# A change to a kernel

A Trainium2 kernel in Tile. Each change is traced through the code before it is run; then its result is given, and at the end why.

## The inputs

From the reference program:

~~~python
D_MODEL = 1024
BATCH = 1
SEQ = 256
DEPTH = 2
DEC_BATCH = 8
DEC_SEQ = 4
PAST_LEN = 2048
PAGE_SIZE = 128
CHUNK = 64
BR_W = D_MODEL // 2
N_BRANCH = 3
M_HEADS = 4
M_HD = BR_W // M_HEADS
M_W = M_HEADS * M_HD
G_HEADS = 4
G_DK = BR_W // (2 * G_HEADS)
G_DV = BR_W // G_HEADS
G_KW = G_HEADS * G_DK
G_VW = G_HEADS * G_DV
G_RANK = 16
G_TAU = 16.0
S_HD = 64
S_HEADS = BR_W // S_HD
S_W = S_HEADS * S_HD
S_GROUPS = 2
S_HG = S_HEADS // S_GROUPS
S_STATE = 64
S_CONV = 4
S_XBC = S_W + 2 * S_GROUPS * S_STATE
P_HEADS = 8
P_NKEYS = 128
P_EXPERTS = P_NKEYS * P_NKEYS
P_QDIM = 256
P_HALF = P_QDIM // 2
P_TOPK = 16
P_BLOCK = 128
DN_ALPHA = (2.0 * DEPTH) ** 0.25
DN_BETA = (8.0 * DEPTH) ** -0.25
EPS = 1e-5
IN_SIZES = (M_W, M_W, M_W, M_W, M_HEADS, M_HEADS,
            G_KW, G_KW, G_VW, G_VW, G_RANK,
            S_W, S_XBC, S_HEADS,
            N_BRANCH * D_MODEL)
IN_W = sum(IN_SIZES)
kernel_name = 'hybrid_mlstm_gla_ssd_peer_step'
~~~

The reference program's inputs, by name, type and shape:

~~~text
x_prompt: float32 [1, 256, 1024]
x_sample: float32 [8, 4, 1024]
state_mlstm_C: float32 [2, 8, 4, 128, 128]
state_mlstm_n: float32 [2, 8, 4, 128]
state_mlstm_m: float32 [2, 8, 4]
state_gla_S: float32 [2, 8, 4, 64, 128]
state_ssm_h: float32 [2, 8, 8, 64, 64]
state_conv: float32 [2, 8, 3, 768]
w_in: float32 [2, 1024, 7968]
m_i_bias: float32 [2, 4]
m_f_bias: float32 [2, 4]
m_norm: float32 [2, 512]
g_a_up: float32 [2, 16, 256]
g_a_bias: float32 [2, 256]
g_norm: float32 [2, 512]
s_conv_w: float32 [2, 4, 768]
s_conv_b: float32 [2, 768]
s_dt_bias: float32 [2, 8]
s_A_log: float32 [2, 8]
s_D: float32 [2, 8]
s_norm: float32 [2, 512]
w_branch: float32 [2, 3, 512, 1024]
w_out: float32 [2, 1024, 1024]
ln1_g: float32 [2, 1024]
ln1_b: float32 [2, 1024]
p_wq: float32 [2, 1024, 2048]
p_keys: float32 [2, 8, 2, 128, 128]
p_u: float32 [2, 16384, 1024]
p_v: float32 [2, 16384, 1024]
ln2_g: float32 [2, 1024]
ln2_b: float32 [2, 1024]
~~~

## The kernel

This version passes the check below. Parts that the changes do not touch are left out, as marked.

~~~python
import math
from contextlib import ExitStack
import concourse.bass as bass
import concourse.tile as tile
from concourse import mybir
F32 = mybir.dt.float32
F32R = mybir.dt.float32r
BF16 = mybir.dt.bfloat16
I32 = mybir.dt.int32
U8 = mybir.dt.uint8
U32 = mybir.dt.uint32
AF = mybir.ActivationFunctionType
OP = mybir.AluOpType
AX = mybir.AxisListType
PSUM = bass.MemoryType.PSUM
DEPTH = 2
T = 288
TP = 256
SEGS = ((0, 128), (128, 128), (256, 32))
NEG = -1.0e30
ALPHA = (2.0 * DEPTH) ** 0.25
# ... lines 22 to 32 stand in the diff
for _name, _w in (("zb", 1), ("mn", 4), ("gn", 4), ("sn", 4), ("sd", 4), ("gab", 2), ("cw", 24), ("cb", 6),
                  ("l1g", 8), ("l1b", 8), ("l2g", 8), ("l2b", 8), ("alog", 1)):
    PC[_name] = _n
    _n += _w
NPC = _n
C_SMALL, C_XBC, C_MQ, C_MK, C_MV, C_GQK, C_GV, C_SZ, C_MO, C_GR, C_GATE = 0, 1, 7, 11, 15, 19, 23, 27, 31, 35, 39
NCT = 63
BRANCHES = (2, 0, 1)
def bc(ap, shape):
    return ap.to_broadcast(shape)
class Kernel:
    def __init__(self, tc, I, O, stop=None, dbg=None):
        self.tc, self.nc, self.I, self.O, self.stop, self.dbg = tc, tc.nc, I, O, stop, dbg
        nc = self.nc
        self.pe, self.ve, self.ac, self.gp, self.sy = nc.tensor, nc.vector, nc.scalar, nc.gpsimd, nc.sync
    def dump(self, name, ap):
        if self.dbg is not None and name in self.dbg:
            self.sy.dma_start(self.dbg[name], ap)
    def ps_pj(self, name):
        return self.psum.tile([128, 512], F32, tag="pj", name=name, bufs=2)
    def ps_rc(self, name):
        return self.psum.tile([128, 512], F32, tag="rc", name=name, bufs=6)
    def build(self):
        tc = self.tc
        with ExitStack() as ctx:
            self.cpool = ctx.enter_context(tc.tile_pool(name="const", bufs=1))
            self.stream = ctx.enter_context(tc.tile_pool(name="stream", bufs=2))
            self.keep = ctx.enter_context(tc.tile_pool(name="keep", bufs=1))
# ... lines 61 to 66 stand in the diff
            for L in range(DEPTH):
                self.L = L
                self.layer()
                if self.stop is not None and self.stop[1] == L:
                    return
            for k in range(8):
                self.sy.dma_start(self.O["y"][:, k], self.xT[:, k])
    def constants(self):
        ve, gp = self.ve, self.gp
# ... lines 76 to 79 left out
        def temp(shape, dt, name):
            return self.ctmp.tile(shape, dt, name=name)
        jp = temp([128, 128], I32, "jp")
        gp.iota(jp, pattern=[[1, 128]], base=0, channel_multiplier=-1)
        ident = const([128, 128], F32, "ident")
        ve.tensor_scalar(ident, jp, 0.0, None, op0=OP.is_equal)
        negm = const([128, 128], F32, "negm")
        ve.tensor_scalar(negm, jp, 0.0, NEG, op0=OP.is_lt, op1=OP.mult)
# ... lines 88 to 101 left out
    def constants2(self):
        ve, gp, ident, negm = self.ve, self.gp, self.ident, self.negm
        def temp(shape, dt, name):
# ... lines 105 to 113 left out
        gp.iota(tj, pattern=[[1, 128]], base=0, channel_multiplier=0)
        si = temp([128, 1], I32, "si")
        gp.iota(si, pattern=[[0, 1]], base=0, channel_multiplier=1)
# ... lines 117 to 120 left out
        ve.tensor_scalar(ts, si, 2, None, op0=OP.logical_shift_right)
        ve.tensor_copy(tf, ts)
        bm8 = self.bm8
        ve.tensor_scalar(bm8, tj[:, :8], tf, None, op0=OP.is_equal)
        ve.tensor_scalar(ti, tj, 2, None, op0=OP.logical_shift_right)
        ve.tensor_scalar(ta, ti, tf, NEG, op0=OP.not_equal, op1=OP.mult)
# ... lines 127 to 132 left out
        iota = self.iota
# ... lines 134 to 138 left out
        ve.tensor_scalar(aident, ident, ALPHA, None, op0=OP.mult)
        sel32 = self.sel32
        ve.tensor_copy(tf, si)
        ve.tensor_scalar(ta, tj, tf, None, op0=OP.subtract)
        ve.tensor_copy(ti, ta)
        ve.tensor_scalar(ti, ti, 31, None, op0=OP.bitwise_and)
# ... lines 145 to 147 left out
        for l in range(7):
# ... lines 149 to 151 left out
            ve.tensor_scalar(ta, ti, tf, 1.0, op0=OP.subtract, op1=OP.is_equal)
# ... lines 153 to 155 left out
    def split(self, r, hi, lo):
        self.ac.activation(hi, r, AF.Copy)
        self.ve.tensor_tensor(lo, r, hi.bitcast(F32), op=OP.subtract)
    def load(self, src):
        r = self.stream.tile([128, 4, 128], F32, tag="raw", name="raw", bufs=NRAW)
        self.sy.dma_start(r, src)
        return r
    def hilo(self, r):
        hi, lo = (self.stream.tile([128, 4, 128], F32R, tag=t, name=t, bufs=NHI) for t in ("hi", "lo"))
# ... lines 165 to 171 stand in the diff
            self.pe.matmul(ps, wh, xh, start=(k == 0), stop=False)
            self.pe.matmul(ps, wh, xl, start=False, stop=False)
            self.pe.matmul(ps, wl, xh, start=False, stop=(k == n - 1))
    def proj(self, src, name, n=T):
        w = self.weights(src)
        ps = self.ps_pj(name)[:, :n]
        self.mm3(ps, [(w[k // 4][0][:, k % 4], w[k // 4][1][:, k % 4], self.xh[:, k, :n], self.xl[:, k, :n])
                      for k in range(8)])
        return ps
    def pc(self, name, i=0, lo=0, hi=128):
        return self.par[lo:hi, PC[name] + i:PC[name] + i + 1]
    def layer(self):
        tc, L, I = self.tc, self.L, self.I
        self.par = self.keep.tile([128, NPC], F32, tag="par", name="par")
        self.sy.dma_start(self.par, I["par"][L])
        self.xh = self.keep.tile([128, 8, T], F32R, tag="xh", name="xh")
        self.xl = self.keep.tile([128, 8, T], F32R, tag="xl", name="xl")
        with tc.tile_pool(name="mix", bufs=1) as self.mx:
# ... lines 190 to 194 left out
    def add(self, src, operands, dones):
        self.jobs += [(src[:, 4 * i:4 * i + 4], operands[i], dones[i]) for i in range(2)]
    def add_x(self, src, xh, xl, done):
        self.add(src, [[(xh[:, 4 * i + k], xl[:, 4 * i + k]) for k in range(4)] for i in range(2)], (None, done))
    def add_z(self, j, done):
# ... lines 200 to 206 stand in the diff
                yield 0
            self.loaded = min(k + NRAW + NHI - 1, len(self.jobs))
            self.loaded += self.loaded % 2
            for i in range(k, self.loaded):
                if i not in raws:
                    raws[i] = self.load(self.jobs[i][0])
                if i < k + NHI and i not in parts:
                    parts[i] = self.hilo(raws[i])
            hi, lo = parts.pop(k)
            _, operands, done = self.jobs[k]
            first = ps is None
            if first:
                ps = self.ps_pj("pz")[:, :T]
            for m, (xh, xl) in enumerate(operands):
                last = m == 3 and done is not None
                self.pe.matmul(ps, hi[:, m], xh, start=(first and m == 0), stop=False)
                yield 1
                self.pe.matmul(ps, hi[:, m], xl, start=False, stop=False)
                yield 1
                self.pe.matmul(ps, lo[:, m], xh, start=False, stop=last)
                if last:
                    done(ps)
                    ps = None
                yield 1
# ... lines 231 to 236 stand in the diff
                return False
        return True
    def until(self, job):
        while not (job() if callable(job) else self.fed >= job):
            assert self.pump(1)
    def all_gates(self, n):
        return all((n, o) in self.gates for o in range(8))
    def exp_ln(self):
        self.ac.add_instruction(mybir.InstLoadActFuncSet(name=self.nc.get_next_instruction_name(), act_func_set_id=6))
    def z4(self, name, dt=F32, tag=None):
        return self.mx.tile([128, 4, T], dt, tag=tag or name, name=name)
    def w2(self, name, n=128):
        if n == 128:
            return self.mx.tile([128, 512], F32, tag="w2", name=name, bufs=NW2)
        return self.mx.tile([128, 128], F32, tag="w5", name=name, bufs=8)
# ... lines 252 to 255 left out
    def row(self, name, p):
        return self.mx.tile([p, T], F32, tag="row", name=name, bufs=NROW)
    def mixers(self):
        ve, ac, pe, L, I, mx = self.ve, self.ac, self.pe, self.L, self.I, self.mx
        self.jobs, self.fed = [], 0
        self.feeder = self.feed()
        NXP = 3 + TP + 56
        xp = []
        for half in range(2):
            t = mx.tile([128, 3, NXP], F32, tag=f"mixed{half}", name=f"xp{half}")
            ve.memset(t[:, :, 0:3], 0.0)
            xp += [t[:, i] for i in range(3)]
        self.xp, self.xps = xp, [a[:, 259:].rearrange("p (b r) -> p b r", r=7) for a in xp]
        cst = mx.tile([128, 6, 8, 3], F32, tag="cst", name="cst")
        self.gp.dma_start(cst, I["conv"][L])
        self.xs = [mx.tile([128, T], F32, tag="xs", name="xs", bufs=5) for _ in range(4)]
        self.bcs = mx.tile([128, 2, T], F32, tag="bc", name="bcs")
        self.late = None
        for c in range(6):
            self.add_z(C_XBC + c, lambda ps, c=c: self.convolve(ps, c))
        self.ss = mx.tile([128, 4, T], F32, tag="sg4", name="ss", bufs=2)
        for i in range(4):
            self.add_z(C_SZ + i, lambda ps, i=i: self.silu(ps, self.ss[:, i]))
        self.add_z(C_SMALL, self.rows)
        self.q, self.k, self.v = self.z4("mq"), self.z4("mk"), self.z4("mv")
        for base, dst, scale in ((C_MQ, self.q, 128 ** -0.5), (C_MK, self.k, 1.0), (C_MV, self.v, 1.0)):
            for h in range(4):
                self.add_z(base + h, lambda ps, d=dst[:, h], s=scale: ac.activation(d, ps, AF.Copy, scale=s))
        self.gqk, self.gv = self.z4("gqk"), self.z4("gv")
        for i in range(4):
            self.add_z(C_GQK + i, lambda ps, i=i: ac.activation(self.gqk[:, i], ps, AF.Copy,
# ... lines 287 to 297 stand in the diff
        for k in range(8):
            self.split(self.xT[:, k], self.xh[:, k], self.xl[:, k])
            if k == 5:
                for c in range(6):
                    ve.tensor_copy(self.xps[c][:, :, 0:3], cst[:, c])
            self.pump(3)
        self.until(10)
        if L == 0:
            consts = self.constants2()
            next(consts)
        self.pump(4)
        self.exp_ln()
        self.until(11)
        gens = self.gens = [self.ssd()]
        if L == 0:
            gens.append(consts)
        more = [(23, self.mlstm), (31, self.gla)]
        while gens or more:
            if more and self.fed >= more[0][0]:
                gens.append(more.pop(0)[1]())
            for g in list(gens):
                if next(g, 0) == 0:
                    gens.remove(g)
                self.pump(RATE[min(len(gens), 3)])
        self.merge()
    def add_gates(self, i, j):
        for i in range(i, j):
            n, o = divmod(i, 8)
            def done(ps, n=n, o=o):
# ... lines 327 to 334 stand in the diff
    def gate_r(self, ps, i):
# ... lines 336 to 345 stand in the diff
        waiting = self.jobs[self.loaded:]
        del self.jobs[self.loaded:]
        x = [(hi[:, k], lo[k]) for k in range(4)]
        for o2 in range(4):
            self.add(self.I["wbr"][self.L, 4 * n + o2], [x, x],
                     [lambda ps, o=2 * o2 + e: self.mix(ps, n, o) for e in range(2)])
        self.jobs += waiting
        self.queued.append(n)
    def mix(self, ps, n, o):
        ve, mo, g = self.ve, self.mixed[o // 4][:, o % 4], self.gates[n, o]
        if n == 0:
# ... lines 357 to 363 stand in the diff
        ac.activation(z0, ps, AF.Identity, bias=self.pc("zb"))
        u0 = self.row("u0", 128)
        ac.activation(u0, z0, AF.Abs)
        ac.activation(u0, u0, AF.Exp, scale=-1.0)
        ac.activation(u0, u0, AF.Ln, bias=1.0)
        self.li = self.row("li", 4)
        ve.tensor_copy(self.li, z0[0:4])
        self.lf = self.row("lf", 4)
        ve.scalar_tensor_tensor(self.lf, z0[32:36], 0.0, u0[32:36], op0=OP.min, op1=OP.subtract)
        self.dt = self.row("dt", 8)
        ve.scalar_tensor_tensor(self.dt, z0[64:72], 0.0, u0[64:72], op0=OP.max, op1=OP.add)
# ... lines 375 to 390 stand in the diff
            ex = self.row("cvx", 128)
            ac.activation(ex, cv, AF.Sigmoid)
            ve.tensor_tensor(self.xs[c] if c < 4 else self.bcs[:, c - 4], cv, ex, op=OP.mult)
        self.late = late
# ... lines 395 to 406 stand in the diff
        acol = mx.tile([8, 1], F32, tag="acol", name="acol")
        ac.activation(acol, self.pc("alog", 0, 0, 8), AF.Exp)
        rs = mx.tile([128, T], F32, tag="rs", name="rs", bufs=2)
        ve.memset(rs, 0.0)
        ve.tensor_copy(rs[0:8], dt)
        da = self.row("da", 8)
        ve.tensor_scalar(da, dt, acol, -1.0, op0=OP.mult, op1=OP.mult)
        lam = self.row("lam", 8)
        ve.tensor_tensor_scan(lam, self.rm[:8], da, 0.0, op0=OP.mult, op1=OP.add)
        ve.tensor_scalar(rs[32:40], lam, -1.0, None, op0=OP.mult)
        dl = self.row("dl", 8)
        for c0, c in ((0, 128), (TP, 4)):
            c1 = TP if c0 == 0 else T
            v = lam[:, c0:c1].rearrange("p (n t) -> p n t", t=c)
            ve.tensor_tensor(dl[:, c0:c1].rearrange("p (n t) -> p n t", t=c),
                             bc(v[:, :, c - 1:c], [8, (c1 - c0) // c, c]), v, op=OP.subtract)
        ac.activation(rs[64:72], dl, AF.Exp)
        hP = mx.tile([128, 4, 64], F32, tag="hP", name="hP")
        ys = act4
        yield 1
        for sg, (c0, n) in enumerate(SEGS):
# ... lines 428 to 433 stand in the diff
            px = self.ps_rc("px")
            for i in range(4):
                pe.transpose(px[:n, i * 128:(i + 1) * 128], act4[i][:, cols], self.ident)
            col = mx.tile([128, 128], F32, tag="col", name="col", bufs=3)
            ve.tensor_copy(col[:n], pt[:n, :128])
            pb = self.ps_rc("pb")
            pe.transpose(pb[:n, :128], act2[:, 0, cols], self.ident)
            hd = lambda a: a[:n].rearrange("p (h d) -> p h d", d=64)
            xdt = self.w2("xdt")
            ve.tensor_tensor(hd(xdt), hd(px), bc(col[:n, 0:8].unsqueeze(2), [n, 8, 64]), op=OP.mult)
            xw = self.w2("xw")
            ve.tensor_tensor(hd(xw), hd(xdt), bc(col[:n, 64:72].unsqueeze(2), [n, 8, 64]), op=OP.mult)
            if smp:
# ... lines 447 to 456 left out
            for g in range(2):
# ... lines 458 to 461 left out
                wg = r4(self.w2(f"w{g}", n))
# ... lines 463 to 481 left out
            py = [self.ps_rc(f"py{g}")[:, :2 * n].rearrange("p (i t) -> p i t", t=n) for g in range(2)]
            for i in range(4):
                g = i // 2
                for h2 in range(2):
                    h = 2 * i + h2
                    h4 = h - 4 * g
                    po = py[g][64 * h2:64 * h2 + 64, i % 2]
# ... lines 489 to 492 left out
                                  start=False, stop=True, skip_group_check=True)
                    elif sg == 2:
                        for b in range(8):
# ... lines 496 to 505 stand in the diff
                for g in range(2):
                    pe.matmul(ph[g * 64:(g + 1) * 64], bt[:n, g * 64:(g + 1) * 64],
                              xw[:n, g * 256:(g + 1) * 256], start=True, stop=True)
                if sg == 0:
                    ac.activation(hP, ph, AF.Copy)
                else:
                    ve.tensor_tensor(hP, hP, bc(el[:, :, n - 1:n], [128, 4, 64]), op=OP.mult)
                    ve.tensor_tensor(hP, hP, ph, op=OP.add)
                    gp.dma_start(O["ph"][L], hP)
# ... lines 515 to 530 left out
        for i in range(4):
            ve.tensor_tensor(ys[i], ys[i], self.ss[:, i], op=OP.mult)
            sq = self.row("sqs", 128)
            ac.activation(sq, ys[i], AF.Square)
            yield 1
            pe.matmul(pr[i // 2], self.ones, sq, start=(i % 2 == 0), stop=(i % 2 == 1))
        for g in range(2):
            rstd = self.row("rss", 128)
            self.rsqrt(rstd, pr[g], 256, lambda: self.row("nt", 128))
            for i in (2 * g, 2 * g + 1):
                ve.scalar_tensor_tensor(ys[i], ys[i], self.pc("sn", i), rstd, op0=OP.mult, op1=OP.mult)
        self.until(lambda: self.all_gates(0))
        yield 1
        for i in range(4):
            self.dump(f"brs{L}_{i}", ys[i])
        self.sigmoids()
        self.exp_ln()
        hi, lo = self.z4("bsh", F32R), []
        for i in range(4):
            lo.append(mx.tile([128, T], F32R, tag="xs", name="bsl", bufs=5))
            self.split(ys[i], hi[:, i], lo[i])
        yield 1
        self.branch(0, hi, lo)
        self.add_gates(NGATE, 8 + NGATE)
    def mlstm(self):
        ve, ac, gp, pe, L, I, O, mx = self.ve, self.ac, self.gp, self.pe, self.L, self.I, self.O, self.mx
        q, k, v = self.q, self.k, self.v
        nS = mx.tile([128, 4, 8], F32, tag="nS", name="nS")
        gp.dma_start(nS, I["n"][L])
        mS = mx.tile([4, 8], F32, tag="mS", name="mS")
        gp.dma_start(mS, I["m"][L])
        li, lf = self.li, self.lf
        b = self.row("b", 4)
        ve.tensor_tensor_scan(b, self.rm[:4], lf, 0.0, op0=OP.mult, op1=OP.add)
        c = li
        ve.tensor_tensor(c, li, b, op=OP.subtract)
# ... lines 567 to 569 left out
        M = lf
        ve.tensor_tensor_scan(M, self.rb, c, 0.0, op0=OP.add, op1=OP.max)
# ... lines 572 to 581 left out
        ve.tensor_tensor(m, b, M, op=OP.add)
        ex = mx.tile([4, 2 * T + 10], F32, tag="ex", name="ex")
        for s, (c0, n, kk) in enumerate(((0, 128, 1), (128, 128, 1), (256, 4, 8))):
            vw = lambda a, o=0: a[:, o + c0:o + c0 + n * kk].rearrange("p (b t) -> p b t", t=n)
            prev = mp[:, s:s + kk]
            last = vw(M)[:, :, n - 1:n]
# ... lines 588 to 594 left out
        mo = mx.tile([4, 9], F32, tag="mo", name="mo")
# ... lines 596 to 608 left out
        hm = q
        for sg, (c0, n) in enumerate(SEGS):
            cols = slice(c0, c0 + n)
            smp = sg == 2
# ... lines 613 to 615 left out
            if smp:
                CS = {}
                def load(u):
                    h, bh = divmod(u, 2)
                    CS[u] = self.st2("CS", [128, 4, 128], I["C"][L][:, h, 4 * bh:4 * bh + 4])
                def mask(u):
                    h, bh = divmod(u, 2)
                    vm = self.w2("vm").rearrange("p (b d) -> p b d", d=128)
                    gp.tensor_tensor(vm[:32], bc(wv[:32, None, h * 128:(h + 1) * 128], [32, 4, 128]),
                                     bc(self.bm8[:32, 4 * bh:4 * bh + 4].unsqueeze(2), [32, 4, 128]), op=OP.mult)
                    return vm
# ... lines 627 to 632 left out
            wg = col[:n, 32:36]
            pv = self.ps_rc("pv")
            for h in range(4):
                pe.transpose(pv[:n, h * 128:(h + 1) * 128], v[:, h, cols], self.ident)
            vt = self.w2("vt")
            ac.activation(vt[:n], pv[:n], AF.Copy)
            wv = self.w2("wv")
            ve.tensor_tensor(hd(wv), hd(pv), bc(wg.unsqueeze(2), [n, 4, 128]), op=OP.mult)
            pk = self.ps_rc("pk")
            for h in range(4):
                pe.transpose(pk[:n, h * 128:(h + 1) * 128], k[:, h, cols], self.ident)
# ... lines 644 to 649 stand in the diff
            St = r4(self.w2("St", n))
            ve.tensor_tensor(St[:n], pd[:n], bc((self.negs if smp else self.negm)[:n, None, :n], [n, 4, n]), op=OP.add)
            for h in range(4):
                ac.activation(St[:n, h], St[:n, h], AF.Exp, bias=col[:n, h:h + 1])
            pm = r4(self.ps_rc("pm"))
            for h in range(4):
                pe.matmul(pm[:, h], sel(h), m[:, cols], start=True, stop=True)
            den = r4(self.w2("den", n))
            ac.activation(den, pm, AF.Exp, scale=-1.0)
            if sg:
                pe_ = r4(self.ps_rc("pein"))
                for h in range(4):
                    pe.matmul(pe_[:, h], sel(h), ex[:, cols], start=True, stop=True)
# ... lines 663 to 680 left out
            pe.matmul(pdn, self.ones[:n], flat(St)[:n], start=True, stop=(sg == 0))
            if sg:
                pe.matmul(pdn, self.ones, flat(qn), start=False, stop=True)
            denf = flat(den)
            sqd = self.w2("dabs", n)[:, :N4]
            ac.activation(sqd, pdn, AF.Abs)
            ve.tensor_tensor(denf, sqd, denf, op=OP.max)
            ve.reciprocal(denf, denf)
            if smp:
# ... lines 690 to 698 stand in the diff
                          skip_group_check=True)
                if sg == 1:
                    pe.matmul(pn[:, h], CP[:, h], qe[:, h], start=False, stop=True, skip_group_check=True)
                elif smp:
                    pe.matmul(pn_[:, h], kt[:32, h * 128:(h + 1) * 128], wgm[:, h], start=True, stop=True)
            if smp:
                yield 1
                for u in range(8):
                    h, bh = divmod(u, 2)
                    if u + 2 < 8:
                        load(u + 2)
# ... lines 710 to 716 left out
                    if u < 7:
                        vm = mask(u + 1)
# ... lines 719 to 729 left out
            if not smp:
# ... lines 731 to 740 left out
                else:
# ... lines 742 to 745 left out
                    gp.dma_start(O["pC"][L], CP)
                    gp.dma_start(O["pn"][L], nP)
            pmu = self.ps_rc("pmu")[:, :N4]
            pe.matmul(pmu, self.ones, hr, start=True, stop=True)
            ve.scalar_tensor_tensor(hr, pmu, -1.0 / 128, hr, op0=OP.mult, op1=OP.add)
            sq = self.w2("sq", n)[:, :N4]
            ac.activation(sq, hr, AF.Square)
            yield 1
            pvar = self.ps_rc("pvar")[:, :N4]
            pe.matmul(pvar, self.ones, sq, start=True, stop=True)
            rstd = self.w2("rstd", n)[:, :N4]
            self.rsqrt(rstd, pvar, 128, lambda: self.w2("nt", n)[:, :N4])
# ... lines 758 to 772 stand in the diff
    def gla(self):
        ve, ac, gp, pe, L, I, O, mx = self.ve, self.ac, self.gp, self.pe, self.L, self.I, self.O, self.mx
        gau = mx.tile([16, 256], F32, tag="gau", name="gau")
        gp.dma_start(gau, I["gau"][L])
        s2 = lambda name: mx.tile([128, 2, T], F32, tag="s2", name=name, bufs=NS2)
        lam = s2("lam")
        for hp in range(2):
            ps = self.ps_rc("pla")[:, :T]
            pe.matmul(ps, gau[:, hp * 128:(hp + 1) * 128], self.ga, start=True, stop=True)
            x = self.row("lax", 128)
            ac.activation(x, ps, AF.Identity, bias=self.pc("gab", hp))
            u = self.row("lau", 128)
# ... lines 785 to 794 left out
        att.append(mx.tile([32, 4, 32], F32, tag="att2", name="att2"))
# ... lines 796 to 808 left out
        for l in range(7):
            B = 1 << l
            nt = T if l < 2 else TP
# ... lines 812 to 828 left out
        ac.activation(QE, lam, AF.Exp, scale=TAU)
# ... lines 830 to 833 left out
        ve.tensor_tensor(QE, QE, q, op=OP.mult)
# ... lines 835 to 837 left out
        ac.activation(KE, KE, AF.Exp, scale=TAU)
        ve.tensor_tensor(KE, KE, k, op=OP.mult)
        yield 1
        SP = mx.tile([128, 2, 128], F32, tag="SP", name="SP")
        hg = v
        for sg, (c0, n) in enumerate(SEGS):
            cols = slice(c0, c0 + n)
            smp = sg == 2
            r4 = lambda a: a[:, :4 * n].rearrange("p (h t) -> p h t", t=n)
            if smp:
                SS = {}
                def load(u):
                    hp, bh = divmod(u, 2)
                    SS[u] = self.st2("SS", [128, 4, 128], I["S"][L][:, hp, 4 * bh:4 * bh + 4])
                def mask(h, bh):
                    vm = self.w2("vm").rearrange("p (b d) -> p b d", d=128)
                    gp.tensor_tensor(vm[:32], bc(vt[:32, None, h * 128:(h + 1) * 128], [32, 4, 128]),
                                     bc(self.bm8[:32, 4 * bh:4 * bh + 4].unsqueeze(2), [32, 4, 128]), op=OP.mult)
                    return vm
# ... lines 857 to 863 left out
            pk = self.ps_rc("pk")
# ... lines 865 to 899 left out
            sq = r4(self.w2("sq", n))
# ... lines 901 to 903 left out
            if not smp:
# ... lines 905 to 910 left out
                else:
                    for hp in range(2):
                        ve.scalar_tensor_tensor(SP[:, hp], SP[:, hp], elc[:, hp:hp + 1], pst[:, hp],
                                                op0=OP.mult, op1=OP.add)
                    gp.dma_start(O["pS"][L], SP)
            pr = self.ps_rc("pr")[:, :4 * n]
            pe.matmul(pr, self.ones, sq.rearrange("p h t -> p (h t)"), start=True, stop=True)
            rstd = self.w2("rstd", n)[:, :4 * n]
            self.rsqrt(rstd, pr, 128, lambda: self.w2("nt", n)[:, :4 * n])
            for h2 in range(2):
                ve.tensor_tensor(hg[:, h2::2, cols], po2[h2], r4(rstd)[:, h2::2], op=OP.mult)
            yield 1
        self.dump(f"hg{L}", hg)
        while 1 not in self.queued:
# ... lines 925 to 941 stand in the diff
            self.late = None
# ... lines 943 to 996 stand in the diff
            with tc.tile_pool(name="wa", bufs=1) as wa:
                self.WA = wa.tile([128, J1, TP], F32, name="WA")
                self.alloc_picks()
                self.jdone = self.tdone = 0
                with tc.tile_pool(name="tk", bufs=1) as self.tk:
                    for _ in self.routing():
                        if _ and self.jdone < J1:
                            self.u_tile()
                with tc.tile_pool(name="wb", bufs=1) as wb:
                    self.WB = wb.tile([128, 128 - J1, TP], F32, name="WB")
                    j0 = self.jdone
                    while self.tdone < TP or self.jdone < 128:
# ... lines 1009 to 1013 left out
            with tc.tile_pool(name="n2", bufs=1) as self.n2:
                self.finish()
    def alloc_picks(self):
        pk = self.pk
        self.pi = pk.tile([128, TP], F32, name="pi")
        self.pj = pk.tile([128, TP], F32, name="pj")
        self.pg = pk.tile([128, TP], F32, name="pg")
# ... lines 1021 to 1023 left out
        self.sd = pk.tile([128, 32], F32, name="sd")
    def slot(self, j):
        return self.WA[:, j] if j < J1 else self.WB[:, j - J1]
    def routing(self):
        ve, ac, sy, pe, L, I, tk = self.ve, self.ac, self.sy, self.pe, self.L, self.I, self.tk
# ... lines 1029 to 1137 left out
    def u_tile(self):
        ac, j, t = self.ac, self.jdone, self.tdone
        self.jdone += 1
        ps = self.proj(self.I["ut"][self.L, j], "pu", TP)
        w = self.slot(j)
        if t < TP:
            ac.activation(w[:, t:], ps[:, t:], AF.Gelu)
        if t:
            ge = self.pk.tile([128, TP], F32, tag="wl", name="ge", bufs=2)
            ac.activation(ge[:, :t], ps[:, :t], AF.Gelu)
            self.ve.tensor_tensor(w[:, :t], w[:, :t], ge[:, :t], op=OP.mult)
    def gates4(self):
        ve, ac, pe, gp, pk = self.ve, self.ac, self.pe, self.gp, self.pk
        t0, jd = self.tdone, self.jdone
        self.tdone += 4
# ... lines 1153 to 1162 stand in the diff
        for W, a, b in ((self.WA, 0, J1), (self.WB, J1, 128)):
            m = min(max(jd, a), b)
            if m > a:
                ve.tensor_tensor(W[:, :m - a, tt], W[:, :m - a, tt], pt[:, a:m], op=OP.mult)
            if m < b:
                ac.activation(W[:, m - a:, tt], pt[:, m:b], AF.Copy)
    def experts(self):
        ve, ac, sy, pe, gp, L, I, pk = self.ve, self.ac, self.sy, self.pe, self.gp, self.L, self.I, self.pk
# ... lines 1171 to 1189 left out
        for _ in work:
            pass
    def sample_experts(self):
        ve, ac, sy, pe, gp, L, I, pk = self.ve, self.ac, self.sy, self.pe, self.gp, self.L, self.I, self.pk
        buf = self.keep.tile([128, 2, 1024], F32, tag="xh", name="gbuf")
        rep = self.keep.tile([128, 2, 1024], F32, tag="xl", name="rep")
# ... lines 1196 to 1215 left out
        ve.tensor_tensor(self.sd, self.sd, self.sg, op=OP.mult)
# ... lines 1217 to 1226 left out
    def finish(self):
        ve, ac, sy, pe, L, I, n2, xT = self.ve, self.ac, self.sy, self.pe, self.L, self.I, self.n2, self.xT
        for g in range(3):
# ... lines 1230 to 1247 left out
            self.rsqrt(rs[:n], mv[:n, 1:2], 1, lambda: n2.tile([128, 1], F32, tag="nt", name="nt", bufs=4)[:n], n)
# ... lines 1249 to 1252 left out
            for d in range(2):
# ... lines 1254 to 1257 left out
                for k in range(4):
                    kk = 4 * d + k
                    ac.activation(xT[:, kk, c0:c0 + n], p[:, k * n:(k + 1) * n], AF.Identity,
                                  bias=self.pc("l2b", kk), scale=self.pc("l2g", kk))
        self.dump(f"x{L}", xT)
def _layout(a):
# ... lines 1264 to 1289 left out
    out["wout"] = tiles(a["w_out"])
    out["wq"] = tiles(a["p_wq"])
# ... lines 1292 to 1299 left out
    cols = lambda v: v.reshape(DEPTH, -1, 128).transpose(0, 2, 1)
# ... lines 1301 to 1332 left out
    return tuple(c(t) for t in (
        y[:TP].reshape(1, TP, 1024), y[TP:].reshape(8, 4, 1024),
        o["pC"].transpose(0, 2, 3, 1)[:, None], o["pn"].transpose(0, 2, 1)[:, None], o["pm"].transpose(0, 2, 1),
        gS(o["pS"], 1), gh(o["ph"], 1), o["pconv"].transpose(0, 3, 2, 1).reshape(DEPTH, 1, 3, 768),
        o["sC"].transpose(0, 3, 2, 4, 1), o["sn"].transpose(0, 3, 2, 1), o["sm"].transpose(0, 2, 1),
        gS(o["sS"], 8), gh(o["sh"], 8), o["sconv"].transpose(0, 3, 4, 2, 1).reshape(DEPTH, 8, 3, 768)))
def kernel(**inputs):
# ... lines 1340 to 1344 left out
    feed, I, O = {}, {}, {}
    for name, a in arrays.items():
        feed["in_" + name] = a
        I[name] = nc.dram_tensor("in_" + name, a.shape, mybir.dt.from_np(a.dtype), kind="ExternalInput").ap()
    for name, shape in _OUTS.items():
        O[name] = nc.dram_tensor("out_" + name, shape, F32, kind="ExternalOutput").ap()
# ... lines 1351 to 1355 left out
~~~

## The check

Each version is built for the chip and then run in the instruction-level simulator with its race detector on. The run must end, and the outputs must be finite and agree with the reference within bounds. A version can fail by a data race, a semaphore race, a deadlock, NaN or inf, wrong values, a read of memory that it has not written, or a refusal by the build. The simulator fills memory that was never written with NaN and refuses most reads of bytes that still belong to an earlier tile. Tile gives a tile its slot at its first write; tiles of one tag take their slots in the order in which the code first writes them, while other ready work may be reordered; a deadlock over slots is found when the kernel is built.

## Change 1, to the kernel above

~~~diff
--- before.py
+++ after.py
@@ -22,11 +22,14 @@
 EPS = 1e-5
 J1 = 108
 NGATE = 12
-NW2 = 12
-NROW = 9
+NW2 = 10
+NROW = 6
 NS2 = 4
-NST = 8
+NST = 6
 NRAW, NHI = 5, 4
+SIGP = 4
+NMIX = 3
+NOI, NOJ = 6, 6
 RATE = (24, 30, 18, 7)
 PC = {}
 _n = 0
@@ -61,6 +64,7 @@
             self.psum = ctx.enter_context(tc.tile_pool(name="psum", bufs=1, space=PSUM))
             with tc.tile_pool(name="ctmp", bufs=1) as self.ctmp:
                 self.constants()
+            self.ahead = []
             self.xT = self.keep.tile([128, 8, T], F32, name="xT")
             for k in range(8):
                 self.sy.dma_start(self.xT[:, k], self.I["x"][:, k])
@@ -165,7 +169,11 @@
         self.split(r, hi, lo)
         return hi, lo
     def weights(self, src):
-        return [self.hilo(self.load(src[:, 4 * i:4 * i + 4])) for i in range(2)]
+        w = []
+        for i in range(2):
+            r = self.ahead.pop(0) if self.ahead else self.load(src[:, 4 * i:4 * i + 4])
+            w.append(r if isinstance(r, tuple) else self.hilo(r))
+        return w
     def mm3(self, ps, pairs):
         n = len(pairs)
         for k, (wh, wl, xh, xl) in enumerate(pairs):
@@ -200,7 +208,7 @@
         self.add_x(self.I["win"][self.L, j], self.xh, self.xl, done)
     def feed(self):
         k = 0
-        raws, parts = {}, {}
+        raws, parts = self.raws, self.parts = {}, {}
         ps = None
         while True:
             while k >= len(self.jobs):
@@ -231,6 +239,8 @@
             self.jobs[k] = None
             k += 1
             self.fed = k // 2
+    def leave(self):
+        self.ahead = [self.parts.get(i, self.raws[i]) for i in sorted(self.raws) if self.jobs[i] is not None]
     def pump(self, n):
         for _ in range(n):
             if next(self.feeder) == 0:
@@ -287,11 +297,11 @@
                                                                 scale=64 ** -0.5 if i < 2 else 1.0))
         for i in range(4):
             self.add_z(C_GV + i, lambda ps, i=i: ac.activation(self.gv[:, i], ps, AF.Copy))
-        self.raw_gates, self.gates, self.sig, self.mixed, self.queued, self.so_done = [], {}, False, None, [], False
+        self.raw_gates, self.gates, self.sig, self.mixed, self.queued, self.sr_done = [], {}, False, None, [], False
         self.so = mx.tile([128, 4, T], F32, tag="sg4", name="so", bufs=2)
         self.add_gates(0, 8)
         for i in range(4):
-            self.add_z(C_MO + i, lambda ps, i=i: self.gate(ps, self.so[:, i], i == 3))
+            self.add_z(C_MO + i, lambda ps, i=i: self.gate(ps, self.so[:, i]))
         for i in range(4):
             self.add_z(C_GR + i, lambda ps, i=i: self.gate_r(ps, i))
         self.add_gates(8, NGATE)
@@ -327,8 +337,7 @@
                 g = self.gates[n, o] = self.mx.tile([128, T], F32, tag="gate", name="gate", bufs=NGATE)
                 self.gate(ps, g)
             self.add_z(C_GATE + i, done)
-    def gate(self, ps, dst, last=False):
-        self.so_done |= last
+    def gate(self, ps, dst):
         self.ac.activation(dst, ps, AF.Sigmoid if self.sig else AF.Copy)
         if not self.sig:
             self.raw_gates.append(dst)
@@ -336,10 +345,12 @@
         if i == 0:
             self.sr = self.mx.tile([128, 4, T], F32, tag="sg4", name="sr", bufs=2)
         self.ac.activation(self.sr[:, i], ps, AF.Copy)
+        self.sr_done = i == 3
     def sigmoids(self):
-        for g in self.raw_gates:
+        while self.raw_gates:
+            g = self.raw_gates.pop(0)
             self.ac.activation(g, g, AF.Sigmoid)
-        self.raw_gates = []
+            self.pump(SIGP)
     def branch(self, n, hi, lo):
         if self.mixed is None:
             self.mixed = [self.z4("mixed0"), self.z4("mixed1")]
@@ -357,7 +368,10 @@
             ve.tensor_tensor(mo, ps, g, op=OP.mult)
         else:
             ve.tensor_tensor(g, ps, g, op=OP.mult)
-            ve.tensor_tensor(mo, mo, g, op=OP.add)
+            (self.gp if n < NMIX else ve).tensor_tensor(mo, mo, g, op=OP.add)
+        if n == 2:
+            self.dump(f"mixed{self.L}_{o}", mo)
+            self.split(mo, self.mh[:, o], self.ml[:, o])
     def rows(self, ps):
         ve, ac = self.ve, self.ac
         z0 = self.row("z0", 128)
@@ -375,16 +389,16 @@
         self.ga = self.row("ga", 16)
         ve.tensor_copy(self.ga, z0[96:112])
     def convolve(self, ps, c):
-        ve, ac = self.ve, self.ac
+        ve, ac, gp = self.ve, self.ac, self.gp
         xp, xps = self.xp[c], self.xps[c]
         ac.activation(xp[:, 3:3 + TP], ps[:, :TP], AF.Copy)
         ac.activation(xps[:, :, 3:7], ps[:, TP:].rearrange("p (b r) -> p b r", r=4), AF.Copy)
         cv = self.row("cv", 128)
-        for o_, view in ((cv[:, :TP], lambda j: xp[:, j:j + TP]),
-                         (cv[:, TP:].rearrange("p (b r) -> p b r", r=4), lambda j: xps[:, :, j:j + 4])):
+        for eng, o_, view in ((ve, cv[:, :TP], lambda j: xp[:, j:j + TP]),
+                              (gp, cv[:, TP:].rearrange("p (b r) -> p b r", r=4), lambda j: xps[:, :, j:j + 4])):
             ac.activation(o_, view(0), AF.Identity, bias=self.pc("cb", c), scale=self.pc("cw", c * 4))
             for j in range(1, 4):
-                ve.scalar_tensor_tensor(o_, view(j), self.pc("cw", c * 4 + j), o_, op0=OP.mult, op1=OP.add)
+                eng.scalar_tensor_tensor(o_, view(j), self.pc("cw", c * 4 + j), o_, op0=OP.mult, op1=OP.add)
         if self.late:
             self.late()
         def late():
@@ -395,12 +409,6 @@
     def ssd(self):
         ve, ac, gp, pe, L, I, O, mx = self.ve, self.ac, self.gp, self.pe, self.L, self.I, self.O, self.mx
         act4, act2, dt = self.xs, self.bcs, self.dt
-        cso = mx.tile([128, 6, 9, 3], F32, tag="cso", name="cso")
-        for c in range(6):
-            ve.tensor_copy(cso[:, c, 8], self.xp[c][:, TP:TP + 3])
-            ve.tensor_copy(cso[:, c, 0:8], self.xps[c][:, :, 4:7])
-        gp.dma_start(O["pconv"][L], cso[:, :, 8])
-        gp.dma_start(O["sconv"][L], cso[:, :, 0:8])
         if self.dbg:
             for i in range(4):
                 self.dump(f"act{L}_{i}", act4[i])
@@ -428,6 +436,12 @@
             cols = slice(c0, c0 + n)
             smp = sg == 2
             if sg == 1:
+                cso = mx.tile([128, 6, 9, 3], F32, tag="cso", name="cso")
+                for c in range(6):
+                    ve.tensor_copy(cso[:, c, 8], self.xp[c][:, TP:TP + 3])
+                    ve.tensor_copy(cso[:, c, 0:8], self.xps[c][:, :, 4:7])
+                gp.dma_start(O["pconv"][L], cso[:, :, 8])
+                gp.dma_start(O["sconv"][L], cso[:, :, 0:8])
                 hS = [self.st2(f"hS{i}", [128, 2, 4, 64], I["h"][L][:, 2 * i:2 * i + 2]) for i in range(4)]
             pt = self.ps_rc("pt")
             pe.transpose(pt[:n, :128], rs[:, cols], self.ident)
@@ -496,10 +510,11 @@
                             pe.matmul(po[:, 4 * b:4 * b + 4], hS[b // 2][g * 64:(g + 1) * 64, b % 2, h4],
                                       ch[g * 64:(g + 1) * 64, h4, 4 * b:4 * b + 4],
                                       start=False, stop=True, skip_group_check=True)
-                ve.scalar_tensor_tensor(ys[i][:, cols], act4[i][:, cols], self.pc("sd", i), py[g][:, i % 2],
-                                        op0=OP.mult, op1=OP.add)
                 if smp:
                     yield 1
+            for i in range(4):
+                ve.scalar_tensor_tensor(ys[i][:, cols], act4[i][:, cols], self.pc("sd", i), py[i // 2][:, i % 2],
+                                        op0=OP.mult, op1=OP.add)
             yield 1
             if not smp:
                 ph = self.ps_rc("ph")[:, :256].rearrange("p (h d) -> p h d", d=64)
@@ -644,6 +659,10 @@
             kt = self.w2("kt")
             ac.activation(kt[:n], pk[:n], AF.Copy)
             yield 1
+            if smp:
+                vm = mask(0)
+                wgm = mx.tile([32, 4, 8], F32, tag="wgm", name="wgm")
+                ve.tensor_tensor(wgm, bc(wg.unsqueeze(2), [32, 4, 8]), bc(self.bm8[:32, None, :], [32, 4, 8]), op=OP.mult)
             pd = r4(self.ps_rc("pd"))
             for h in range(4):
                 pe.matmul(pd[:n, h], sel(h, n), nM[:, cols], start=True, stop=True)
@@ -690,9 +709,6 @@
                 yield 1
             pn = r4(self.ps_rc("pn"))
             if smp:
-                wgm = mx.tile([32, 4, 8], F32, tag="wgm", name="wgm")
-                vm = mask(0)
-                ve.tensor_tensor(wgm, bc(wg.unsqueeze(2), [32, 4, 8]), bc(self.bm8[:32, None, :], [32, 4, 8]), op=OP.mult)
                 pn_ = self.ps_rc("pn_")[:, :32].rearrange("p (h b) -> p h b", b=8)
             for h in range(4):
                 pe.matmul(pn[:, h], vt[:n, h * 128:(h + 1) * 128], St[:n, h], start=(h == 0 or not smp), stop=(sg == 0),
@@ -758,15 +774,22 @@
             ve.tensor_tensor(hm[:, :, cols], r4(hr), r4(rstd), op=OP.mult)
             yield 1
         self.dump(f"hm{L}", hm)
-        self.until(lambda: self.so_done and self.all_gates(1))
+        self.until(lambda: self.sr_done and self.all_gates(1))
         self.sigmoids()
+        for i in range(4):
+            u = self.row("sgr", 128)
+            ac.activation(u, self.sr[:, i], AF.Sigmoid)
+            gp.tensor_tensor(self.sr[:, i], self.sr[:, i], u, op=OP.mult)
+            self.pump(SIGP)
         if len(self.gens) > 1:
             self.exp_ln()
         hi, lo = self.z4("bmh", F32R, "mk"), self.z4("bml", F32R, "mv")
-        for i in range(4):
-            ve.scalar_tensor_tensor(hm[:, i], hm[:, i], self.pc("mn", i), self.so[:, i], op0=OP.mult, op1=OP.mult)
-            self.dump(f"brm{L}_{i}", hm[:, i])
-            self.split(hm[:, i], hi[:, i], lo[:, i])
+        for i in range(5):
+            if i < 4:
+                ve.scalar_tensor_tensor(hm[:, i], hm[:, i], self.pc("mn", i), self.so[:, i], op0=OP.mult, op1=OP.mult)
+                self.dump(f"brm{L}_{i}", hm[:, i])
+            if i:
+                self.split(hm[:, i - 1], hi[:, i - 1], lo[:, i - 1])
             yield 1
         self.branch(1, hi, [lo[:, i] for i in range(4)])
         self.add_gates(8 + NGATE, 24)
@@ -925,17 +948,19 @@
             yield 1
         self.sig = True
         hi, lo = self.z4("bgh", F32R, "gqk"), self.z4("bgl", F32R, "mq")
-        for i in range(4):
-            u = self.row("sgr", 128)
-            ac.activation(u, self.sr[:, i], AF.Sigmoid)
-            ve.tensor_tensor(u, self.sr[:, i], u, op=OP.mult)
-            ve.scalar_tensor_tensor(hg[:, i], hg[:, i], self.pc("gn", i), u, op0=OP.mult, op1=OP.mult)
-            self.dump(f"brg{L}_{i}", hg[:, i])
-            self.split(hg[:, i], hi[:, i], lo[:, i])
+        for i in range(5):
+            if i < 4:
+                ve.scalar_tensor_tensor(hg[:, i], hg[:, i], self.pc("gn", i), self.sr[:, i], op0=OP.mult, op1=OP.mult)
+                self.dump(f"brg{L}_{i}", hg[:, i])
+            if i:
+                self.split(hg[:, i - 1], hi[:, i - 1], lo[:, i - 1])
             yield 1
         self.sigmoids()
         self.until(lambda: self.all_gates(2))
+        self.mh = self.keep.tile([128, 8, T], F32R, tag="xh", name="mh")
+        self.ml = self.keep.tile([128, 8, T], F32R, tag="xl", name="ml")
         self.branch(2, hi, [lo[:, i] for i in range(4)])
+        self.ending()
     def silu(self, ps, dst):
         if self.late:
             self.late()
@@ -943,54 +968,78 @@
         ex = self.row("sx", 128)
         self.ac.activation(ex, ps, AF.Sigmoid)
         self.ve.tensor_tensor(dst, ps, ex, op=OP.mult)
-    def rsqrt(self, dst, x, count, temp, n=128):
+    def rsqrt(self, dst, x, count, temp, n=128, between=()):
         ve, ac = self.ve, self.ac
         v, q = temp(), temp()
         ac.activation(dst, x, AF.Ln, bias=self.epsc[:n, 0:1], scale=1.0 / count)
         ac.activation(dst, dst, AF.Exp, scale=-0.5, bias=self.lnhalf[:n, 0:1])
         ve.tensor_scalar(v, x, -1.0 / count, -EPS, op0=OP.mult, op1=OP.add)
+        for f in between:
+            f()
         ac.activation(q, dst, AF.Square, scale=2.0)
         ve.tensor_tensor(v, v, q, op=OP.mult)
         ve.scalar_tensor_tensor(dst, v, 3.0, dst, op0=OP.add, op1=OP.mult)
-    def merge(self):
-        ve, ac, sy, pe, L, I, O, mx = self.ve, self.ac, self.sy, self.pe, self.L, self.I, self.O, self.mx
-        while self.pump(24):
-            pass
-        mixed = self.mixed
-        for i in range(2):
-            self.dump(f"mixed{L}_{i}", mixed[i])
-        mh = self.keep.tile([128, 8, T], F32R, tag="xh", name="mh")
-        ml = self.keep.tile([128, 8, T], F32R, tag="xl", name="ml")
-        for k in range(8):
-            self.split(mixed[k // 4][:, k % 4], mh[:, k], ml[:, k])
-        xT = self.xT
-        self.xh, self.xl = mh, ml
-        pmu = self.ps_rc("pmu")[:, :T]
+    def ending(self):
+        ve, gp, L, I, xT = self.ve, self.gp, self.L, self.I, self.xT
+        self.psum6 = self.row("psum6", 128)
         def out(ps, o):
             ve.scalar_tensor_tensor(xT[:, o], xT[:, o], ALPHA, ps, op0=OP.mult, op1=OP.add)
-        self.jobs, self.feeder = [], self.feed()
+            self.ended = o == 7
+            if 0 < o < 6:
+                gp.tensor_tensor(self.psum6, xT[:, 0] if o == 1 else self.psum6, xT[:, o], op=OP.add)
         for o in range(8):
-            self.add_x(I["wout"][L, o], mh, ml, lambda ps, o=o: out(ps, o))
-        for o in range(8):
-            self.pump(24)
-            if o:
-                pe.matmul(pmu, self.ones, xT[:, o - 1], start=(o == 1), stop=False)
-        pe.matmul(pmu, self.ones, xT[:, 7], start=False, stop=True)
-        pvar = self.ps_rc("pvar")[:, :T]
-        for o in range(8):
-            ve.scalar_tensor_tensor(xT[:, o], pmu, -1.0 / 1024, xT[:, o], op0=OP.mult, op1=OP.add)
-            sq = self.row("sqn", 128)
-            ac.activation(sq, xT[:, o], AF.Square)
-            pe.matmul(pvar, self.ones, sq, start=(o == 0), stop=(o == 7))
+            self.add_x(I["wout"][L, o], self.mh, self.ml, lambda ps, o=o: out(ps, o))
+        self.last = len(self.jobs) // 2
+        for m in range(4):
+            self.jobs += [(I["wq"][L, m][:, 4 * i:4 * i + 4], None, None) for i in range(2)]
+    def merge(self):
+        ve, ac, gp, pe, xT = self.ve, self.ac, self.gp, self.pe, self.xT
+        self.until(self.last - 1)
+        self.exp_ln()
+        pm1 = self.ps_rc("pm1")[:, :T]
+        pe.matmul(pm1, self.ones, self.psum6, start=True, stop=True)
+        pvar, pm2 = self.ps_rc("pvar")[:, :T], self.ps_rc("pm2")[:, :T]
+        sq = {}
+        def centre(o):
+            ve.scalar_tensor_tensor(xT[:, o], pm1, -1.0 / 768, xT[:, o], op0=OP.mult, op1=OP.add)
+            sq[o] = self.w2("sqn")[:, :T]
+            ac.activation(sq[o], xT[:, o], AF.Square)
+        def add_up(o):
+            pe.matmul(pvar, self.ones, sq[o], start=(o == 0), stop=(o == 7))
+            if o > 5:
+                pe.matmul(pm2, self.ones, xT[:, o], start=(o == 6), stop=(o == 7))
+        self.pump(5)
+        for o in range(7):
+            centre(o)
+            self.pump(2)
+            if o > 1:
+                add_up(o - 2)
+        while not self.ended:
+            self.pump(1)
+        centre(7)
+        for o in range(5, 8):
+            add_up(o)
+        m = self.row("mun", 128)
+        ac.activation(m, pm2, AF.Copy, scale=1.0 / 1024)
+        v = self.row("vn", 128)
+        ac.activation(v, pm2, AF.Square, scale=1.0 / 1024)
+        ve.scalar_tensor_tensor(v, pvar, 1.0 / 1024, v, op0=OP.mult, op1=OP.subtract)
         rstd = self.row("rsn", 128)
-        self.rsqrt(rstd, pvar, 1024, lambda: self.row("nt", 128))
+        for o in range(4, 8):
+            gp.tensor_tensor(xT[:, o], xT[:, o], m, op=OP.subtract)
+        self.rsqrt(rstd, v, 1, lambda: self.w2("nt")[:, :T], between=[
+            lambda o=o: ve.tensor_tensor(xT[:, o], xT[:, o], m, op=OP.subtract) for o in range(4)])
         self.xh = self.keep.tile([128, 8, T], F32R, tag="xh", name="hh")
         self.xl = self.keep.tile([128, 8, T], F32R, tag="xl", name="hl")
-        for o in range(8):
-            ve.tensor_tensor(xT[:, o], xT[:, o], rstd, op=OP.mult)
-            ve.tensor_scalar(xT[:, o], xT[:, o], self.pc("l1g", o), self.pc("l1b", o), op0=OP.mult, op1=OP.add)
-            self.split(xT[:, o], self.xh[:, o], self.xl[:, o])
-        self.dump(f"h1{L}", xT)
+        for o in range(9):
+            if o < 8:
+                ve.tensor_tensor(xT[:, o], xT[:, o], rstd, op=OP.mult)
+                ac.activation(xT[:, o], xT[:, o], AF.Identity, bias=self.pc("l1b", o), scale=self.pc("l1g", o))
+                ac.activation(self.xh[:, o], xT[:, o], AF.Copy)
+            if o:
+                ve.tensor_tensor(self.xl[:, o - 1], xT[:, o - 1], self.xh[:, o - 1].bitcast(F32), op=OP.subtract)
+        self.leave()
+        self.dump(f"h1{self.L}", xT)
     def peer(self):
         tc = self.tc
         with tc.tile_pool(name="pk", bufs=1) as self.pk:
@@ -1153,10 +1202,14 @@
         ps = self.ps_rc("pg").rearrange("p (t j) -> p t j", j=128)
         for t in range(4):
             c = slice(t0 + t, t0 + t + 1)
-            oi = pk.tile([128, 128], F32, tag="oi", name="oi", bufs=4)
-            gp.tensor_scalar(oi, self.iota, self.pi[:, c], None, op0=OP.is_equal)
-            oj = pk.tile([128, 128], F32, tag="oj", name="oj", bufs=4)
-            ve.tensor_scalar(oj, self.iota, self.pj[:, c], self.pg[:, c], op0=OP.is_equal, op1=OP.mult)
+            oi = pk.tile([128, 128], F32, tag="oi", name="oi", bufs=NOI)
+            if t < 3:
+                gp.tensor_scalar(oi, self.iota, self.pi[:, c], None, op0=OP.is_equal)
+            else:
+                ac.activation(oi, self.iota, AF.Abs, scale=-1.0, bias=self.pi[:, c])
+                ac.activation(oi, oi, AF.Relu, scale=-1.0, bias=1.0)
+            oj = pk.tile([128, 128], F32, tag="oj", name="oj", bufs=NOJ)
+            (ve if t < 3 else gp).tensor_scalar(oj, self.iota, self.pj[:, c], self.pg[:, c], op0=OP.is_equal, op1=OP.mult)
             pe.matmul(ps[:, t], oi, oj, start=True, stop=True)
         pt = ps.rearrange("p t j -> p j t")
         tt = slice(t0, t0 + 4)
~~~

### Trace

1. The hunks, in order.
- Constants: `NW2` 12→10, `NROW` 9→6, `NST` 8→6; new `SIGP`, `NMIX`, `NOI`, `NOJ`.
- `self.ahead`, `weights`, `feed`, `leave`: `raw`/`hi`/`lo` tiles carried from `merge` into `proj`.
- `mixers`, `gate`, `gate_r`: flag `sr_done` replaces `so_done`.
- `sigmoids`: pumps the feeder after each gate.
- `mix`: the add into `mo` goes to GpSimd; `n == 2` splits into `mh`, `ml`.
- `convolve`: the sample columns' `scalar_tensor_tensor` goes to GpSimd.
- `ssd`: `cso` block moved into `sg == 1`; reads of PSUM `py` moved after the loop.
- `mlstm`: `vm = mask(0)` and `wgm` earlier; silu of `sr` done here; split skewed by one.
- `gla`: split skewed; `mh`, `ml` on tags `xh`, `xl`; calls `ending`.
- `rsqrt` gains `between`; `merge` rewritten with `psum6`, `pm1`, `pm2`, `pvar`.
- `gates4`: fourth `oi` on ScalarE, fourth `oj` on GpSimd, 6 slots each.

2. New GpSimd operands. The Trainium skill, page "PSUM — Partial Sum Buffer", states that GpSimd cannot touch PSUM. `mo`, `g`, `sr`, `u`, `psum6` (a `row` tile despite its name), `xT`, `m`, `cv`, `xps`, `oj` all come from SBUF pools. `ps` is read only by `ve` and `ac`. No PSUM operand reaches GpSimd.

3. The opcode in `convolve`: `eng.scalar_tensor_tensor(o_, view(j), self.pc("cw", c * 4 + j), o_, ...)` with `eng = gp`, shape [128, 8, 4], two tensor inputs and a pointer scalar. Is that instruction legal on GpSimd? Every printed `scalar_tensor_tensor` of the passing code is on `ve`; in the printed lines GpSimd runs only `iota`, `tensor_tensor`, `tensor_scalar` and DMAs. The Trainium skill names this instruction only on the page "VectorE: DVE Perf Modes", among Vector instructions, and does not say whether GpSimd accepts it. No line closes the question. It is met at c = 0 of layer 0, the first job. The fourth `oj` uses `gp.tensor_scalar` with two pointer scalars and two ops; the printed GpSimd form has one. That stays a smaller open point.

4. `row` slots in `convolve`, 6. Trip c writes `cv(c)`, then `late` writes `cvx` and reads `cv(c-1)`: three live at most. `silu` adds `sx`. Six hold them.

5. `row` slots in `rows`. Write order: `z0`, `u0`, `li`, `lf`, `dt`, `ga`: six tiles, six slots. `ga` reads `z0[96:112]`; with all six live it still finds the sixth slot, because earlier `cv`/`sx` tiles are finished. `u0` frees after `dt`, `z0` after `ga`. Held long: `li`, `lf` (mlstm), `dt`, `ga` (gla). Two are free.

6. `ssd` head. `da` takes one, `lam` the other: live `li`, `lf`, `ga`, `dt`, `da`, `lam`. `dt`'s printed readers are `rs[0:8]` and `da`, so it frees; `da` frees after the scan. `dl` fits and frees after `rs[64:72]`. Live afterwards: `li`, `lf`, `ga`, possibly `lam`. `mlstm` adds `b` (5); `m` and `nM` are bound in left-out lines between 567 and 594, so whether they are `row` tiles of their own is not shown. `gla` frees `ga` only after the second `pla` matmul, and `lax`, `lau` of hp = 0 want two slots first. That matmul needs only `gau`, `ga` and an `rc` slot, so it can be ordered ahead. `ssd`'s end needs `rss` plus two `nt` at once (`v` and `q` meet in `ve.tensor_tensor(v, v, q)`). A slot deadlock is possible, but the total cannot be formed from printed lines. The same holds for `w2` at 10, where `vm` now lives longer, and for `NST`.

7. `cso` against `mixed0/1`. `xp` shares tags `mixed{half}` with `self.mixed`, one slot each. The copies from `xp` are written at `sg == 1`, before `branch(0)` at the end of the same generator; the slot waits for those readers, which depend on nothing later.

8. `mask(0)` reads `wv`, written above it in the same segment; `wgm` reads `wg = col[:n, 32:36]`, also earlier. Both names exist.

9. `sr`. `until(sr_done ...)` makes all four columns written before the silu. The jobs `C_GR` were queued in `mixers`, so the pump reaches them. `sr` takes the slot of `ss`, whose readers are in `ssd`'s tail. `gla` waits on `1 not in self.queued`, set by `branch(1)` after the silu, so it reads the finished `sr` exactly once transformed.

10. `sigmoids` with pumping. Gates made during the pump are appended and popped by the same `while`. In `ssd`, gates 8 to 11 get their sigmoid early or in `mlstm`'s call, once either way. Gates 12 to 19 are queued after `branch(0)`, so their slots are freed by earlier `mix` jobs. In `gla`, `self.sig = True` precedes, so nothing new is appended.

11. `mh` on tag `xh`. Its first write, in `mix(n=2)`, waits for all readers of the old `xh`. `until(all_gates(2))` has run every `add_z` job first. `branch(2)` inserts before `waiting`, and `ending` appends the `wout` jobs behind, so all eight `mh[:, o]` are written before their first read.

12. `merge` by hand. With `branch(2)` and `ending` together, `len(jobs)` is even and `last` counts pairs. `until(last - 1)`: `fed` rises on the pump after a job's twelfth yield, which also emits one matmul of pair 7; `out(0..6)` are done and `psum6` holds rows 0 to 5. Then 5 + 7×2 = 19 pumps: 20 of 24 matmuls. The `while` does four more; the last calls `out(7)` and yields, so the job with `None` operands is never entered.

13. The arithmetic. `pm1/768` is a per-token shift μ1. After centring, rows 0 to 5 sum to zero over 768 elements, so the total is `pm2`, and `m = pm2/1024` is the remaining mean. `v = pvar/1024 - m²` is the variance; `count = 1` fits. `add_up` runs 0..4 in the loop, then 5, 6, 7; `start`/`stop` match, in three separate banks. At most three or four `sqn` tiles are live of 10.

14. `leave`. Call the first `wq` job W. At k = W-1: loaded = W+7, rounded to W+8 = len; `parts` cover W..W+2. Job W-1 is still not `None`, since `self.jobs[k] = None` follows the last yield. `leave` therefore includes i = W-1, whose part was popped, as `self.raws[W-1]`: the second half of `wout[7]`. `ahead` has nine entries and starts one early.

15. Following step 14: the first `weights` call would get `wout` data, and every later half is shifted by one; after eight pops one stale `wq` half goes to m = 4. Whether something resumes the feeder: no pump follows `ended`. `raw` has 5 slots; W-1, if kept for a later `hilo`, plus W+3..W+7 ask for six, consumed in order, with `hi`/`lo` full: W..W+2 are live, and W-1's old slot frees. So no deadlock follows, and the result is finite but wrong queries, provided `routing` (left out) calls `weights`.

16. Check of step 14: line 231 `self.jobs[k] = None` sits outside the `for m` loop, after `yield 1`. `self.ended` resets to False at `out(0)`. The off-by-one stands on the printed lines. `gates4`'s `relu(1 - |pi - iota|)` is an exact one-hot for integers.

17. Weighing. The `leave` fault gives wrong values but only at run time. Step 3 is met at the build, first, yet rests on no stated rule; the slot counts are unformed. The fault the printed lines prove is step 14: mismatched `wq` weights change the routing, so wrong values are forecast, with a refusal of the GpSimd instruction as the main rival.

Verdict before the run: it gives wrong values (chance of passing: 7 in 100).

### Result

The version was refused by the build.

~~~text
ValueError: I-225: Engine Pool is invalid for TensorScalarPtr instruction. Must be DVE. A scalar_tensor_tensor runs only on the Vector engine (DVE), and the compiler refuses the program. Use nc.vector.scalar_tensor_tensor
  line 246, in pump: if next(self.feeder) == 0:
  line 236, in feed: done(ps)
  line 285, in <lambda>: self.add_z(C_XBC + c, lambda ps, c=c: self.convolve(ps, c))
  line 401, in convolve: eng.scalar_tensor_tensor(o_, view(j), self.pc("cw", c * 4 + j), o_, op0=OP.mult, op1=OP.add)
~~~

## Trying a fix

The message says that a `scalar_tensor_tensor` becomes a TensorScalarPtr instruction that Pool may not run. The change pairs the sample columns with `gp` in `convolve`, and line 401 issues `eng.scalar_tensor_tensor`. Step 3 met this line and left its legality open. A repair can supply multiply and add in forms GpSimd takes: a `tensor_scalar` with one pointer scalar, as `oi` has in `gates4`, then a `tensor_tensor`. That keeps the work on GpSimd. No other printed `gp` call has the refused form. The patch also closes the fault of step 14, which the refusal hides: `leave` runs while `self.jobs[k]` of the last `wout` half is still set, so `ahead` gets nine entries. Counting from `2 * self.last` leaves the eight `wq` halves.

~~~diff
--- before.py
+++ after.py
@@ -241,5 +241,5 @@
             self.fed = k // 2
     def leave(self):
-        self.ahead = [self.parts.get(i, self.raws[i]) for i in sorted(self.raws) if self.jobs[i] is not None]
+        self.ahead = [self.parts.get(i, self.raws[i]) for i in sorted(self.raws) if i >= 2 * self.last]
     def pump(self, n):
         for _ in range(n):
@@ -399,5 +399,10 @@
             ac.activation(o_, view(0), AF.Identity, bias=self.pc("cb", c), scale=self.pc("cw", c * 4))
             for j in range(1, 4):
-                eng.scalar_tensor_tensor(o_, view(j), self.pc("cw", c * 4 + j), o_, op0=OP.mult, op1=OP.add)
+                if eng is ve:
+                    ve.scalar_tensor_tensor(o_, view(j), self.pc("cw", c * 4 + j), o_, op0=OP.mult, op1=OP.add)
+                else:
+                    ct = self.w2("ct", 32)[:, :32].rearrange("p (b r) -> p b r", r=4)
+                    gp.tensor_scalar(ct, view(j), self.pc("cw", c * 4 + j), None, op0=OP.mult)
+                    gp.tensor_tensor(o_, o_, ct, op=OP.add)
         if self.late:
             self.late()
~~~

Both GpSimd instructions have forms that the passing kernel uses, and `ct` borrows a `w5` slot, of which there are eight, and frees it after its add; no new tag takes space. `leave` now hands over the eight `wq` halves alone. The main remaining risk is a slot deadlock with `NROW` at 6 or `NW2` at 10, which the refusal would have hidden, then the unseen order in which `routing` takes its weights. Chance of passing: 57 in 100.

The patched version passed the check.

The run confirms the cure: GpSimd takes the multiply and the add as two instructions, and these steps for the sample columns stay there. It gives up the fused form, for two instructions and a `w5` temporary per tap. Issuing the refused call on `ve` would also do. The `leave` edit rests on the recount in step 14, since no run tested that hunk alone. The order in which `routing` takes its weights stands in left-out lines, so only the passed run speaks for it. The patched version was not run on a chip.

## Why change 1 failed

The deciding rule comes from the message: a `scalar_tensor_tensor` runs only on the Vector engine. The refusal comes while the instruction is traced, before scheduling or simulation. Before the change `convolve` issued this call on `ve` for both column ranges, and that protected it.

On a chip. The build refuses this version, so no program exists and nothing reaches a chip.

The trace in hindsight. Step 3 found the line and noted "No line closes the question". Step 17 went wrong: it kept the refusal only as a rival because it "rests on no stated rule" and ranked the run-time `leave` fault above it. That forecast needed GpSimd to accept this opcode; step 2 checked only memory. Every printed `scalar_tensor_tensor` of the passing kernel is on `ve`, and an unclosed question at the build comes before any run-time fault.

Step 14's off-by-one holds on recount (20 + 4 = 24 matmuls, nine entries in `ahead`), but its effect was never run. The slot deadlock feared in step 6 did not occur: the patched version was built and run with `NROW = 6`, `NW2 = 10` and `NST = 6`. The same run settles step 3's smaller open point, since `gp.tensor_scalar` with two pointer scalars was accepted.

To carry over. When a change moves an instruction from `ve` to `gp`, check the opcode against the engine as well as the operands' memory: `scalar_tensor_tensor` runs only on the Vector engine.
